# A change to a kernel

A Trainium2 kernel in raw Bass. Each change is traced through the code before it is run; then its result is given, and at the end why.

## The inputs

From the reference program:

~~~python
D_MODEL = 2048
BATCH = 1
SEQ = 256
DEPTH = 2
N_A = DEPTH // 2
N_B = DEPTH - N_A
SSM_WIDTH = D_MODEL
SSM_GROUP = 16
SSM_GROUPS = SSM_WIDTH // SSM_GROUP
SSM_STATE = 64
N_HEADS = 16
N_KV = 4
HPG = N_HEADS // N_KV
HEAD_DIM = D_MODEL // N_HEADS
ATT_WIDTH = N_HEADS * HEAD_DIM
N_BRANCH = 3
CMP_LEN = 32
CMP_STRIDE = 16
SEL_LEN = 64
SEL_TOPK = 16
WINDOW = 512
WIN_QBLOCK = 128
SEL_QCHUNK = 32
SEL_BONUS = 1e3
NEG = -1e30
EPS = 1e-6
DEPTH_2 = 1
GDN_HEADS = 8
GDN_HEAD_DIM = 128
GDN_WIDTH = GDN_HEADS * GDN_HEAD_DIM
GDN_CONV = 4
GDN_CHUNK = 64
MOBA_HEADS = 8
MOBA_HEAD_DIM = 128
MOBA_WIDTH = MOBA_HEADS * MOBA_HEAD_DIM
MOBA_BLOCK = 256
MOBA_TOPK = 3
MOBA_Q_CHUNK = 16
REL_BUCKETS = 32
REL_MAX_DIST = 2048
D_FF = ((8 * D_MODEL // 3 + 255) // 256) * 256
PROJ_SPLITS = (GDN_WIDTH,) * 4 + (GDN_HEADS,) * 2 + (MOBA_WIDTH,) * 3 + (D_MODEL,) * 2
D_PROJ = sum(PROJ_SPLITS)
RMS_EPS = 1e-6
NEG_INF = -1e30
_drawn_inputs = setup_inputs
def setup_inputs(seed=0):
    out = dict(first_inputs(seed))
    for name, value in second_inputs(seed + 1).items():
        if name != "x":
            out[name + "_2"] = value
    return out
def setup_inputs(seed=0):
    import zlib
    import numpy as np
    out = dict(_drawn_inputs(seed))
    spreads = {}
    factors = {'norm_g': 8.0,
     'mod_b': 8.0,
     'ssm_lam_re': 8.0,
     'ssm_b_glu': 8.0,
     'kv_norm_g': 8.0,
     'kv_mod_b': 8.0,
     'cmp_pe': 8.0,
     'cmp_b1': 8.0,
     'cmp_b2': 26.499,
     'q_norm_w_2': 6.084,
     'k_norm_w_2': 5.703}
    for name, (base, spread) in spreads.items():
        noise = np.random.default_rng([zlib.crc32(name.encode()), seed]).standard_normal(out[name].shape)
        drawn = base * np.exp(spread * noise) if base else spread * noise
        out[name] = __import__('jax').numpy.asarray(drawn.astype(out[name].dtype))
    for name, factor in factors.items():
        out[name] = (out[name] * factor).astype(out[name].dtype)
    return out
~~~

## The kernel

This version passes the check below. Parts that the changes do not touch are left out, as marked.

~~~python
import math
from contextlib import ExitStack
import numpy as np
import concourse.bass as bass
import concourse.mybir as mybir
F32 = mybir.dt.float32
ALU = mybir.AluOpType
ACT = mybir.ActivationFunctionType
AX_X = mybir.AxisListType.X
ds = bass.ds
P = 128
T = 256
TT = T // P
D = 2048
KD = D // P
QUARTER = KD // 4
RING = 4
SLOT_COLS = 256
SLOT = KD * SLOT_COLS
# ... lines 20 to 24 left out
GH, CH = 8, 64
# ... lines 26 to 41 left out
for _name, _n in COLS:
    COL[_name] = (sum(n for _, n in COLS[:len(COL)]), _n)
NCOLS = sum(n for _, n in COLS)
CONSTS = [("ident", 128), ("causal", 256), ("cum", 128), ("same", 128), ("decay_neg", 128),
          ("strict", 64), ("cmp_neg", 30), ("cmp_one", 30), ("iota", 256)]
CON = {}
# ... lines 48 to 64 stand in the diff
LBASE = {n: sum(c for _, c in LATE[:k]) for k, (n, _) in enumerate(LATE)}
LCOUNT = dict(LATE)
LSLOTS = sum(c for _, c in LATE)
EARLY = sum(n for _, n in ORDER)
SPLIT = {"zc": range(8), "o": range(1, 8), "ga": range(1, 8), "gb": range(4), "gb2": range(4),
         "bra": range(1, 8), "brb": (1, 2, 3, 5, 6), "out2": range(1, 8)}
SPLITS = [(n, k) for n, _ in LATE if n in SPLIT for k in SPLIT[n]]
# ... lines 72 to 75 left out
def build(nc, t):
    ctx = ExitStack()
    with ctx:
        def sb(name, shape):
            return ctx.enter_context(nc.sbuf_tensor(name, shape, F32))
        def sem(name):
            return ctx.enter_context(nc.semaphore(name))
        ring = sb("ring", [P, RING, SLOT])
        xT = sb("xT", [P, KD, T])
        hT = sb("hT", [P, KD, T])
        arena = sb("arena", [P, 6 * 4096])
# ... lines 87 to 93 left out
        w_gate = sb("w_gate", [P, KD, 48])
        w_beta = sb("w_beta", [P, KD, 16])
# ... lines 96 to 100 left out
        mod = sb("mod", [P, 128])
        gain = sb("gain", [P, KD])
        rstd = sb("rstd", [P, T])
        small = sb("small", [P, 328])
        bank = [ctx.enter_context(nc.psum_tensor(f"bank{k}", [P, 512], F32)) for k in range(RING)]
        aux = ctx.enter_context(nc.psum_tensor("aux", [P, 2048], F32))
        def B(k, lo=0, n=4096):
            return arena[:, 4096 * k + lo:4096 * k + lo + n]
        def tiles(ap):
            return ap.rearrange("p (j n) -> p j n", n=T)
        def col(name, lo=0, n=None):
            o, m = COL[name]
            return cols[:, o + lo:o + lo + (m - lo if n is None else n)]
# ... lines 114 to 116 left out
        ident = cst("ident")
        def A(k, lo=0, n=512):
            return aux[:, 512 * k + lo:512 * k + lo + n]
# ... lines 120 to 123 left out
        SH0, SC0, GT0, KSH, KSC, SH1, SC1, GT1 = (mod[:, 16 * k:16 * k + 16] for k in range(8))
        cols_in = sem("cols_in")
        x_in = sem("x_in")
        x_again = sem("x_again")
        params_in = sem("params_in")
        weights_in = [sem(f"weights_in{k}") for k in range(RING)]
        products = sem("products")
        slot_free = [sem(f"slot_free{k}") for k in range(RING)]
        acc_ready = sem("acc_ready")
        acc_used = sem("acc_used")
        c_ready = sem("c_ready")
# ... lines 135 to 141 stand in the diff
        h_ready = sem("h_ready")
        x_ready = sem("x_ready")
        stored = sem("stored")
        def wait_free(eng, n, r):
            eng.wait_ge(slot_free[n % RING], r + n // RING + 1)
        def wait_landed(eng, n, r):
            eng.wait_ge(weights_in[n % RING], 16 * r + 16 * (n // RING + 1))
        def load(sp, n, r, src):
            dst, from_ = src
            wait_free(sp, n, r)
# ... lines 152 to 159 stand in the diff
                    for x, (n, r) in enumerate(mod_slots(name, i, p)):
                        load(sp, n, r, mod_src(i, 2 * PAIRS[name] + 2 * p + x))
                for p in range(2):
                    for k in (2 * p, 2 * p + 1):
                        n, r = place(name, i, k)
                        load(sp, n, r, src(i, k))
                        if k % 2 == 0:
                            rows(p)
        def tiles_of(name, count=SLOT):
            view = t["t_" + name]
            def src(i, k):
                from_ = view[k:k + 1] if isinstance(i, int) and i == 0 else view[ds(4 * i + k, 1)]
                return (lambda slot: slot[:, 0:count]), from_.rearrange("o p n -> (o p) n")
            return src
        def steps(eng, name, body, count=None):
            count = DENSE[name] if count is None else count
            if count // 4 > 1:
                with eng.Fori(0, count // 4) as i:
                    for k in range(4):
                        body(i, k)
            else:
                for k in range(count - count % 4):
                    body(0, k)
            for k in range(count - count % 4, count):
                body(0, k)
# ... lines 185 to 190 stand in the diff
            wait_landed(pe, n, r)
            wait_free(pe, n, r)
            return n % RING
        def dense(pe, name, act, kd=KD, ready=None):
            def body(i, k):
                s = slot_ready(pe, name, i, k)
                w = ring[:, s, :].rearrange("p (j n) -> p j n", n=SLOT_COLS)
                for f in range(2):
                    for j in range(kd):
                        if ready and k == 0 and f == 0 and j % ready[2] == 0:
                            pe.wait_ge(ready[0], ready[1] + j // ready[2] + 1)
                        last = nc.tensor.matmul(bank[s][:, T * f:T * f + T], w[:, j, P * f:P * f + P], act[:, j, :],
                                                start=j == 0, stop=j == kd - 1)
                last.then_inc(products, 1)
            if name not in TURNS:
                steps(pe, name, body)
                return
            pairs = DENSE[name] // 2
            for m in range(DENSE[name]):
                body(m // 4, m % 4)
# ... lines 211 to 216 stand in the diff
            for f in range(2):
                for j in range(KD):
                    if ready and f == 0 and j % QUARTER == 0:
                        pe.wait_ge(ready[0], ready[1] + j // QUARTER + 1)
                    last = nc.tensor.matmul(bank[s][:, T * f:T * f + T], w[:, j, P * f:P * f + P], act[:, j, :],
                                            start=j == 0, stop=j == KD - 1)
            last.then_inc(products, 1)
        def dense_piece(s, act, first, count):
# ... lines 225 to 229 left out
            if first + count == 2 * KD:
                last.then_inc(products, 1)
        def dense_rows(pe, name, act):
            def body(i, k):
# ... lines 234 to 239 left out
                last.then_inc(products, 1)
# ... lines 241 to 244 left out
        def mod_pair(dve, name, i, k):
# ... lines 246 to 260 left out
            for s in (s0, s1):
                nc.vector.nop().then_inc(slot_free[s], 1)
        def mod_columns(pe, name, i, k):
            def column(x, f):
                at = 512 * MOD_BANK[name] + 4 * k + 2 * x + f
                return aux[:, slice(8 * i + at, 8 * i + at + 1) if isinstance(i, int) else ds(8 * i + at, 1)]
            pe.wait_ge(acc_ready, 2 * i + TURNS[name] + k + 1)
            for x in range(2):
                for f in range(2):
                    last = nc.tensor.matmul(column(x, f), ACC[name][:, k % 2, x, P * f:P * f + P], ones[:, 0:1],
                                            start=True, stop=True)
            last.then_inc(acc_used, 1)
# ... lines 273 to 280 left out
            nc.vector.tensor_tensor(mod[:, at:at + 16], A(MOD_BANK[name], 0, 16), col("mod_b", at, 16), ALU.add)
            dve.drain()
        def mod_rows(n, out):
            w = ring[:, n % RING, :].rearrange("p (j n) -> p j n", n=SLOT_COLS)
            for a in range(KD // 4):
                for q in range(4):
                    j = 4 * a + q
                    last = nc.tensor.matmul(out[32 * q:32 * q + 32, :], c_act[:, j:j + 1].to_broadcast([P, 32]), w[:, j, :],
                                            start=a == 0, stop=a == KD // 4 - 1)
            last.then_inc(rows_ready_m, 1)
        def mod_row_columns(stage, dst):
            for f in range(2):
                last = nc.tensor.matmul(dst[:, f:f + 1], stage[:, P * f:P * f + P], sel[:], start=True, stop=True)
            last.then_inc(cols_ready, 1)
        def product_ready(act, name, i, k):
            act.wait_ge(products, 4 * i + PBASE[name] + k + 1)
            act.wait_ge(params_in, 16 * N_PARAMS)
            n, r = place(name, i, k)
            return n % RING
        def loop_wait(act, sem, value):
            act.wait_ge(sem, value)
            act.wait_ge(params_in, 16 * N_PARAMS)
        def drain_to(act, name, dst, func=ACT.Copy, scale=1.0):
            def body(i, k):
                s = product_ready(act, name, i, k)
                at = slice(2 * k, 2 * k + 2) if isinstance(i, int) else ds(8 * i + 2 * k, 2)
                nc.scalar.activation(dst[:, at, :], bank[s][:].rearrange("p (f n) -> p f n", f=2), func,
                                     scale=scale).then_inc(slot_free[s], 1)
            steps(act, name, body)
        def wait_drained(eng, name):
            n = BASE[name] + COUNT[name] - 1
            eng.wait_ge(slot_free[n % RING], n // RING + 2)
        SQUARES = {"out": (1, B(1), None), "o": (9, B(0), B(3)), "out2": (17, B(1), None)}
        def act_mean_square(act, sq):
            act.wait_ge(x_ready, 1)
            nc.scalar.activation(sq, xT[:].rearrange("p j n -> p (j n)"), ACT.Square).then_inc(sq_ready, 1)
            act_root(act, 0)
        def act_root(act, k):
            act.wait_ge(ms_ready, k + 1)
            nc.scalar.activation(rstd[:], A(0, 0, T), ACT.Sqrt, scale=1.0 / D, bias=eps[:]).then_inc(std_ready, 1)
# ... lines 321 to 341 left out
        SUMS = {"out": 1, "o": 2, "out2": 3}
# ... lines 343 to 350 left out
        def act_residual(act, name, dst, k):
            first, sq, sq_gain = SQUARES[name]
            o = COL["final_g"][0]
            def body(i, k):
# ... lines 355 to 360 left out
                nc.scalar.activation(to, from_, ACT.Copy).then_inc(slot_free[s], 1)
# ... lines 362 to 403 left out
        GAINED = {"o": B(5), "out2": B(3)}
        gained_ready = sem("gained_ready")
        def pe_ahead(pe, name, w, out):
            x, ready = tiles(GAINED[name]), 8 * (SUMS[name] - 2)
            pe.wait_ge(gained_ready, ready + 7)
            for tiles_, f in ((range(KD - 2), 0), (range(KD - 2), 1), (range(KD - 2, KD), 0), (range(KD - 2, KD), 1)):
                if f == 0 and tiles_[0]:
                    pe.wait_ge(gained_ready, ready + 8)
# ... lines 412 to 424 left out
        def dve_scaled_rows(dve, name, r):
            x = tiles(GAINED[name])
            for q in range(4):
                at = slice(QUARTER * q, QUARTER * q + QUARTER)
                nc.vector.tensor_tensor(hT[:, at, :], x[:, at, :], rep(r, QUARTER), ALU.mult).then_inc(h_ready, 1)
            dve.drain()
        def act_late_residual(act, name, dst, k):
# ... lines 432 to 441 left out
            for s in range(LCOUNT[name]):
                if s in SPLIT[name]:
                    late_keep(act, name, s)
                else:
                    late_drain(act, name, s, two_tiles(dst, s))
# ... lines 447 to 472 left out
        def dve_rstd(dve, k):
            dve.wait_ge(std_ready, k + 1)
            nc.vector.reciprocal(rstd[:], rstd[:])
            dve.drain()
        def dve_modulated(dve, dst, g, scale, shift, r=None, signal=True):
# ... lines 478 to 480 left out
            for q in range(4):
# ... lines 482 to 490 left out
                if signal:
                    last.then_inc(h_ready, 1)
            dve.drain()
        def dve_residual(dve, name, out, gate):
            def body(i, k):
# ... lines 496 to 498 left out
                dve.wait_ge(slot_free[n % RING], r + n // RING + 2)
# ... lines 500 to 527 left out
        def wait_early(eng, s):
            eng.wait_ge(slot_free[s], len(range(s, EARLY, RING)) + 1)
# ... lines 530 to 539 left out
        def late_load(sp, name, k, count=SLOT):
            n = LBASE[name] + k
            if n < LRING:
                wait_early(sp, (EARLY + n) % RING)
            else:
                sp.wait_ge(late_done, n - LRING + 1)
            sp.dma_start(late_raw[n % LRING][:, 0:count], t["t_" + name][k]).then_inc(late_in[n % LRING], 16)
        def late_stream(sp, name, first=0, last=None):
# ... lines 548 to 556 left out
        def late_plain(pe, name, k, act, first=0, count=None, ready=None, rows=False):
# ... lines 558 to 563 left out
            for x in range(first, end):
                f, j = x // kd, x % kd
                if ready and f == 0 and j % QUARTER == 0:
                    pe.wait_ge(ready[0], ready[1] + j // QUARTER + 1)
# ... lines 568 to 591 left out
        def late_split(pe, name, k, x, t_all, halves, first=0, count=None):
# ... lines 593 to 620 left out
        def late_keep(act, name, k):
            n, m = LBASE[name] + k, SPLIT_INDEX[name, k]
            loop_wait(act, late_first, m + 1)
            nc.scalar.copy(join_keep[n % 2], late_bank(n)[0][:, 0:P]).then_inc(late_kept, 1)
        def late_drain(act, name, k, to, func=ACT.Copy, scale=1.0, rows=False):
# ... lines 626 to 629 left out
        def late_act(act, name, k, x, func):
            act.wait_ge(params_in, 16 * N_PARAMS)
# ... lines 632 to 635 left out
        def dve_sums(dve, name, k, parts=(0, 1)):
# ... lines 637 to 639 left out
            if 0 in parts:
                if m == 0:
                    wait_early(dve, (EARLY + LRING) % RING)
# ... lines 643 to 657 left out
        def dve_join(dve, name, k, to):
            v, n, m = nc.vector, LBASE[name] + k, SPLIT_INDEX[name, k]
            one, two = late_bank(n)
            dst = to.rearrange("p f n -> p (f n)")
# ... lines 662 to 703 left out
        o_halves = four(hT[:].rearrange("p j n -> p (j n)"), 8)
        _flat = w_gate[:].rearrange("p j n -> p (j n)")
        h_halves = [con[:, P:9 * P].rearrange("p (j n) -> p j n", n=P),
                    [_flat.rearrange("p (j n) -> p j n", n=P), cmp_w2[:].rearrange("p a (j n) -> p (a j) n", n=P)],
                    h_quarters[0][1],
                    E[:, 1024:2048].rearrange("p (j n) -> p j n", n=P)]
# ... lines 710 to 716 stand in the diff
                             (small[64:128, 0:64], t["log_step"][1:2, :].to_broadcast([64, 64]))):
                sp.dma_start(dst, src).then_inc(cols_in, 16)
            for dst, src in ((con[:, 0:NCON], t["con"]), (xT[:], t["xT"])):
                sp.dma_start(dst, src).then_inc(x_in, 16)
# ... lines 721 to 728 stand in the diff
                sp.dma_start(dst, src).then_inc(params_in, 16)
        def act_start(act):
            for k in range(RING):
                act.nop().then_inc(slot_free[k], 1)
            act.wait_ge(cols_in, 48)
            nc.scalar.activation(c_act[:], col("c"), ACT.Silu).then_inc(c_ready, 1)
        def dve_start(dve):
            nc.vector.memset(ones[:], 1.0)
            nc.vector.memset(eps[:], EPS)
            dve.wait_ge(x_in, 32)
# ... lines 739 to 800 stand in the diff
        dt, mag, turns, c_re, c_im = (small[:, 64 * k:64 * k + 64] for k in range(5))
        mag2 = dt
# ... lines 803 to 811 left out
        bT_kept = sem("bT_kept")
# ... lines 813 to 823 left out
        k0_ready = sem("k0_ready")
# ... lines 825 to 834 left out
        def dve_ssm_params(dve):
# ... lines 836 to 884 left out
            v.tensor_tensor(t1, t2, c_im, ALU.mult)
            v.tensor_tensor(t4, t3, c_im, ALU.mult)
            v.tensor_tensor(t5, t2, c_re, ALU.mult)
            dve.drain()
            v.tensor_tensor(t6, t0, t1, ALU.subtract)
            v.tensor_tensor(t7, t4, t5, ALU.add)
# ... lines 891 to 897 stand in the diff
                v.tensor_tensor(g(re), g(x_re), bc(a_re, 2 * CG), ALU.mult)
# ... lines 899 to 904 stand in the diff
                dve.drain()
                v.tensor_tensor(im, im, tmp, ALU.add)
# ... lines 907 to 922 stand in the diff
                    at = slice(32 * (4 * b + k), 32 * (4 * b + k) + 32)
                    last = nc.tensor.matmul(A(2 + m, 32 * b, 32)[32 * k:32 * k + 32, :], BB[2 + m][:, at], c[:, at],
                                            start=True, stop=True)
            if b == SBLOCKS - 1:
# ... lines 927 to 933 stand in the diff
            dve.drain()
            nc.vector.tensor_tensor(K0, K0, A(3), ALU.subtract)
# ... lines 936 to 940 left out
        def act_trig(act, b):
# ... lines 942 to 950 left out
            nc.scalar.activation(COS[b % 2], COS[b % 2], ACT.Copy, scale=-2.0, bias=1.0).then_inc(trig_ready, 1)
# ... lines 952 to 959 left out
        def act_ssm(act):
            def finish(b):
                act.wait_ge(ysum_ready, b + 1)
                nc.scalar.activation(u_all[:, b, :], u_all[:, b, :], ACT.Gelu_apprx_tanh).then_inc(y_kept, 1)
            for b in range(SBLOCKS):
# ... lines 965 to 968 left out
                if b % 2:
                    i, k, n, m, row, turn = z_place(b)
# ... lines 971 to 978 stand in the diff
            nc.scalar.activation(B(1), B(1), ACT.Silu).then_inc(z_kept, 1)
        def pe_ssm(pe):
# ... lines 981 to 990 left out
            def outputs(b):
# ... lines 992 to 1000 left out
                for m, (c, z, r) in enumerate(((CA_RE, zc, 0), (CA_RE, zs, 1), (CA_IM, zs, 0), (CA_IM, zc, 1))):
                    for k in range(4):
                        rows, at = slice(32 * k, 32 * k + 32), 32 * (4 * b + k)
                        nc.tensor.matmul(y[rows, 1:P], c[:, at:at + 32], z[:, k, r, 0:P - 1], start=False, stop=m == 3)
                for m, (c, z, r) in enumerate(((C_RE, zc, 0), (C_RE, zs, 1), (C_IM, zs, 0), (C_IM, zc, 1))):
                    for k in range(4):
# ... lines 1007 to 1013 stand in the diff
                    outputs(b - 1)
# ... lines 1015 to 1020 left out
                if b % 2 == 0:
                    if m:
                        old, old_turn = row_place(m - 1)
                        wait_free(pe, old + RING, old_turn)
# ... lines 1025 to 1029 left out
            wait_free(pe, row + RING, turn)
            mod_row_columns(rstd[:], z_rows[:, 256 + 14:256 + 16])
        def dve_turns(dve, b):
            dve.wait_ge(turns_ready, b + 1)
            nc.vector.tensor_scalar(ROUNDED, PH, ROUND, ROUND, ALU.add, ALU.subtract).then_inc(rounded, 1)
        def dve_ssm(dve):
# ... lines 1036 to 1040 left out
            v.nop().then_inc(bu_used, 1)
            dve_turns(dve, 1)
            for b in range(SBLOCKS):
# ... lines 1044 to 1067 left out
                v.tensor_tensor(zc[:, :, 0, :], z[:, :, 0, :], co3, ALU.mult)
                v.scalar_tensor_tensor(zc[:, :, 1, :], z[:, :, 1, :], -1.0, co3, ALU.mult, ALU.mult)
# ... lines 1070 to 1076 stand in the diff
        def pool_ssm(pool):
            g = nc.gpsimd
            def turns_of(b):
# ... lines 1080 to 1086 left out
                g.tensor_tensor(PH, PH, ROUNDED, ALU.subtract).then_inc(frac_ready, 1)
            pool.wait_ge(angle_ready, 1)
            pool.wait_ge(x_in, 32)
            pool.wait_ge(h_ready, 4)
# ... lines 1091 to 1100 left out
        def act_glu(act):
            s_all = tiles(B(2))
            def body(i, k):
# ... lines 1104 to 1110 left out
                last.then_inc(slot_free[s], 1)
            steps(act, "glu", body)
        def dve_glu(dve):
            for s in range(DENSE["glu"]):
# ... lines 1115 to 1120 left out
                dve.wait_ge(slot_free[n % RING], r + n // RING + 2)
# ... lines 1122 to 1138 left out
        vg = W[:, 1024:1536].rearrange("p (b t n) -> p b t n", b=2, t=TT)
        vcg = W[0:NCMP, 1536:1664]
# ... lines 1141 to 1147 stand in the diff
        vc_kept = sem("vc_kept")
        gates_ready = sem("gates_ready")
# ... lines 1150 to 1170 left out
        def act_kv(act):
            drain_to(act, "kv", tiles(B(4)))
            def body(i, k):
                s = product_ready(act, "kvrow", i, k)
                nc.scalar.copy(v_row[:, k // 2, :, SLOT_COLS * (k % 2):SLOT_COLS * (k % 2) + SLOT_COLS],
                               bank[s][:].rearrange("p (t n) -> p t n", t=TT)).then_inc(slot_free[s], 1)
            steps(act, "kvrow", body)
        def dve_cmp_in(dve):
            wait_drained(dve, "kv")
# ... lines 1180 to 1185 left out
        def pe_cmp(pe):
            pe.wait_ge(cmp_ready, 1)
            for k in range(2):
# ... lines 1189 to 1194 left out
                last.then_inc(products, 1)
# ... lines 1196 to 1201 left out
        def act_cmp(act):
            for k in range(2):
                s = product_ready(act, "cmp", 0, k)
                nc.scalar.activation(hid[:, k, :], bank[s][:, 0:60], ACT.Gelu_apprx_tanh,
                                     bias=col("cmp_b1", k, 1)).then_inc(hid_act, 1)
                act.wait_ge(hid_act, k + 1)
                act.nop().then_inc(slot_free[s], 1)
            act.wait_ge(cmp_out, 1)
            nc.scalar.activation(kcT, A(1, 0, 60), ACT.Identity, bias=col("cmp_b2", 0, 1)).then_inc(kc_kept, 1)
        def dve_cmp(dve):
            dve.wait_ge(cmp_out, 1)
            nc.vector.tensor_tensor(vcr.rearrange("p (h d) -> p h d", h=KV),
# ... lines 1214 to 1219 stand in the diff
                    last = nc.tensor.matmul(A(3, T, T)[32 * q:32 * q + 32, :], w_gate[:, k, first:first + 32], hT[:, k, :],
                                            start=j == 0, stop=j == KD // 2 - 1)
# ... lines 1222 to 1230 left out
        def act_gates_raw(act):
            act.wait_ge(gates_summed, 1)
            nc.scalar.copy(gate_rows, A(3, T, T)).then_inc(gates_raw, 1)
# ... lines 1234 to 1244 left out
        def dve_zc(dve):
            nc.vector.tensor_tensor(gate_fold, ident[:, 0:64], ident[:, 64:128], ALU.add).then_inc(folds_ready, 1)
# ... lines 1247 to 1270 left out
        def act_attend(act):
# ... lines 1272 to 1281 left out
            for g in range(KV):
# ... lines 1283 to 1286 left out
                nc.scalar.copy(vcg, vcr[:, ds(P * g, P)]).then_inc(group_staged, 1)
# ... lines 1288 to 1355 left out
        def dve_attend(dve):
# ... lines 1357 to 1359 left out
            v.nop().then_inc(o_used, 1)
# ... lines 1361 to 1501 left out
        def act_final0(act):
            act.wait_ge(ms2_ready, 1)
            nc.scalar.activation(rstd2, rstd2, ACT.Sqrt, scale=1.0 / D, bias=eps[:]).then_inc(std_ready, 1)
# ... lines 1505 to 1709 left out
        def sp_solve(sp):
# ... lines 1711 to 1717 left out
            src = Ls.rearrange("h c j i -> (h c) (j i)")
            for c in range(4):
                dst = arena[:, 5 * 4096:6 * 4096]
                dst = bass.AP(tensor=dst.tensor, offset=dst[c:c + 1].offset, ap=[[dst.ap[0][0] * 4, 32], [1, 4096]])
                sp.dma_start(dst, src).then_inc(L_in, 16)
# ... lines 1723 to 1755 left out
        def act_scan(act):
            def body(h):
# ... lines 1758 to 1771 left out
                for c in range(NCH):
                    r = slice(CH * (c % 2), CH * (c % 2) + CH)
                    act.wait_ge(vnew_ready, NCH * h + c + 1)
                    nc.scalar.copy(VN[r], A(2, 0, P)[r]).then_inc(vnew_kept, 1)
# ... lines 1776 to 1782 left out
                nc.scalar.copy(o_all[:, ds(h, 1), :], o_bank.rearrange("p (o n) -> p o n", o=1)).then_inc(oh_kept, 1)
# ... lines 1784 to 1837 left out
        def dve_scan(dve):
            v = nc.vector
            v.nop().then_inc(oh_kept, 1)
# ... lines 1841 to 1912 left out
        def dve_norms(dve):
# ... lines 1914 to 1922 left out
            for s in range(2):
# ... lines 1924 to 1930 left out
                v.scalar_tensor_tensor(r, r, (q_scaled, col("k_norm"))[s], aux[:], ALU.mult, ALU.mult).then_inc(norm_used, 1)
# ... lines 1932 to 1935 left out
            v.scalar_tensor_tensor(x, x, col("o_norm"), aux[:], ALU.mult, ALU.mult).then_inc(norm_used, 1)
# ... lines 1937 to 1948 left out
        rel_in = sem("rel_in")
        rel_ready = sem("rel_ready")
# ... lines 1951 to 1959 stand in the diff
            sp.wait_ge(head_done, GH + 1)
# ... lines 1961 to 1967 left out
        def sp_bias(sp):
            sp.wait_ge(rel_out, 32)
            sp.wait_ge(norm_sums, 1)
            R = t["scratch_R"]
            sp.dma_start(B(2, 3072, 2 * P), t["flips"]).then_inc(bias_in, 16)
            for f, first, n in ((0, 0, P), (1, P, T)):
                src = bass.AP(tensor=R.tensor, offset=P - P * f, ap=[[1, P], [512, GH], [1, n]])
                sp.dma_start(bias[:, :, first:first + n], src).then_inc(bias_in, 16)
# ... lines 1976 to 1981 left out
        def act_bias(act):
            act.wait_ge(rel_ready, 1)
            nc.scalar.copy(by_dist[0], A(3, 0, T)[0:GH])
            nc.scalar.copy(by_dist[1], A(3, T, T)[0:GH]).then_inc(rel_kept, 1)
        def act_qkb(act):
            act.wait_ge(conv_ready, 6)
            for name, dst in (("qb", tiles(B(0, 0, 2048))), ("kb", tiles(B(0, 2048, 2048)))):
                for s in range(LCOUNT[name]):
                    late_drain(act, name, s, two_tiles(dst, s))
            for s in range(LCOUNT["vb"]):
                if s == 3:
                    act_bias(act)
                late_drain(act, "vb", s, vb_row[:, :, SLOT_COLS * s:SLOT_COLS * s + SLOT_COLS])
# ... lines 1995 to 2004 left out
        def act_moba(act):
            for u, (g, f) in enumerate(MB):
# ... lines 2007 to 2010 left out
                nc.scalar.copy(mPT[:, 0:512 * (f + 1)], aux[:, 1024:1024 + 512 * (f + 1)]).then_inc(pT_kept, 1)
# ... lines 2012 to 2113 left out
        HALF = KD // 2
# ... lines 2115 to 2146 left out
        def sp_ffn(sp):
            def load(n, from_, half=HALF):
                sp.dma_start(ffn_slot[n % FRING][:, 0:4 * half * P], from_).then_inc(f_in[n % FRING], 16)
# ... lines 2150 to 2204 left out
        def act_keep(act, pair, firsts, done):
            loop_wait(act, f_first, firsts)
            nc.scalar.copy(f_keep[pair][:, 0:P], bank[2 * pair][:, 0:P]).then_inc(f_kept, 1)
            loop_wait(act, f_done, done)
            nc.scalar.copy(f_keep[pair][:, P:2 * P], bank[2 * pair + 1][:, 0:P]).then_inc(f_kept, 1)
# ... lines 2210 to 2306 left out
        block = ctx.enter_context(nc.Block())
        @block.sync
# ... lines 2309 to 2319 stand in the diff
            stream(sp, "kvrow", tiles_of("kvrow"))
            stream(sp, "cmp", tiles_of("cmp"))
            stream_mixed(sp, "q", tiles_of("q"), mod_tiles)
# ... lines 2323 to 2339 left out
            for q in range(4):
                at = slice(QUARTER * q, QUARTER * q + QUARTER)
                sp.wait_ge(x_ready, 1 + 3 * 8 + QUARTER // 2 * (q + 1))
                sp.dma_start(t["out"][:, at, :], xT[:, at, :]).then_inc(stored, 16)
            sp.wait_ge(stored, 16 * 4)
        @block.tensor
# ... lines 2346 to 2352 stand in the diff
            pe_residual(pe, "out", tiles(B(2)), (glu_ready, 0, 2))
            dense(pe, "kv", tiles(B(0)), ready=(h_ready, 4, QUARTER))
            dense_rows(pe, "kvrow", tiles(B(0)))
            pe_cmp(pe)
            dense(pe, "q", hT, ready=(h_ready, 8, QUARTER))
# ... lines 2358 to 2364 left out
            for s in range(LCOUNT["gdn"]):
# ... lines 2366 to 2369 left out
                if s == AHEAD - 1:
                    pe.wait_ge(h_ready, 16)
# ... lines 2372 to 2420 left out
        def _(act):
            act_start(act)
# ... lines 2423 to 2430 stand in the diff
            act_kv(act)
            act_cmp(act)
            drain_to(act, "q", q_all, ACT.Copy, SCALE)
# ... lines 2434 to 2479 left out
        def _(pool):
# ... lines 2481 to 2486 left out
        def _(dve):
            dve_start(dve)
# ... lines 2489 to 2503 stand in the diff
            dve_cmp(dve)
            dve_mods(dve, "q")
            dve_zc(dve)
            dve_attend(dve)
            nc.vector.tensor_tensor(gain[:], col("final_g"), col("mix_g"), ALU.mult)
            dve_late_residual(dve, "o", tiles(B(1)), o_halves, tiles(B(2)), GT1, gain)
# ... lines 2510 to 2561 left out
def ring_tiles(x, w_qg, w_in, kv):
    def cut(w):
        return w.reshape(-1, P, w.shape[1] // SLOT_COLS, SLOT_COLS).transpose(2, 1, 0, 3).reshape(w.shape[1] // SLOT_COLS, P, -1)
    def part(w, first, name):
        return cut(w[:, first:first + SLOT_COLS * (COUNT | LCOUNT)[name]])
    z_first = D + 48
# ... lines 2568 to 2574 stand in the diff
        "q": cut(w_qg[:, 0:D]), "zc": part(w_qg, z_first, "zc"),
        "zs": zs.reshape(2, 4, 2, P, SLOT).swapaxes(0, 1).reshape(16, P, SLOT),
        "o": cut(x["nsa_w_o"][0]), "gdn": part(w_in, 0, "gdn"), "za": part(w_in, 3072, "za"),
        "qb": part(w_in, 4112, "qb"), "kb": part(w_in, 4112 + D // 2, "kb"), "vb": part(w_in, 6160, "vb"),
        "ga": part(w_in, 7184, "ga"), "gb": part(w_in, 9232, "gb"), "gb2": part(w_in, 9232 + D // 2, "gb2"),
        "bra": cut(x["w_branch_gdn_2"][0]), "brb": cut(x["w_branch_moba_2"][0]), "out2": cut(x["w_out_2"][0]),
# ... lines 2581 to 2583 left out
def lay_out(x):
# ... lines 2585 to 2602 left out
    kv = x["w_kv"].reshape(D, 6, 512)[:, [0, 1, 2, 4, 3, 5]].reshape(D, 3072)
# ... lines 2604 to 2622 left out
    out |= {"t_" + n: w for n, w in ring_tiles(x, w_qg, w_in, kv).items()}
# ... lines 2624 to 2639 left out
~~~

## The check

Each version is built for the chip and then run in the instruction-level simulator with its race detector on. The run must end, and the outputs must be finite and agree with the reference within bounds. A version can fail by a data race, a semaphore race, a deadlock, NaN or inf, wrong values, a read of memory that it has not written, or a refusal by the build. The simulator fills memory that was never written with NaN and refuses most reads of bytes that still belong to an earlier tile. The race detector takes semaphore waits and drains, with what follows from them, as order. Queue order serves between TensorE's matmuls and transposes, except in the row-tile case below; on another engine it does not order a compute instruction's write after an earlier compute instruction's read, whatever the distance. It also counts as data races, when nothing orders them, two engines on one PSUM bank and 32-partition quadrant, reads included; two matmuls from different row tiles of one tiling mode into one bank and quadrant; and two Pool instructions in which different Q7 cores both read or both write the same 16 partitions, the cores being counted from each operand's start partition. A wait on an engine's compute instruction covers its earlier compute instructions. Most reads of SBUF or PSUM bytes last written under another tensor's name are refused, padding included.

## Change 1, to the kernel above

~~~diff
--- before.py
+++ after.py
@@ -48,17 +48,18 @@
 for _name, _n in CONSTS:
     CON[_name] = (sum(n for _, n in CONSTS[:len(CON)]), _n)
 NCON = sum(n for _, n in CONSTS)
-ORDER = [("mod0", 16), ("u", 16), ("z", 16), ("glu", 16), ("out", 16), ("kv", 16), ("kvrow", 4),
+ORDER = [("mod0", 20), ("u", 8), ("z", 16), ("glu", 16), ("out", 16), ("kv", 16), ("kvrow", 4),
          ("cmp", 2), ("q", 16)]
 BASE = {}
 for _name, _n in ORDER:
     BASE[_name] = sum(n for _, n in ORDER[:len(BASE)])
 COUNT = dict(ORDER)
 MIXED = ("u", "z", "glu", "out", "kv", "q")
-DENSE = {n: 0 if n == "mod0" else c // 2 if n in MIXED else c for n, c in ORDER}
+DENSE = {n: 0 if n == "mod0" else 8 if n == "u" else c // 2 if n in MIXED else c for n, c in ORDER}
 PBASE = {n: sum(DENSE[m] for m, _ in ORDER[:k]) for k, (n, _) in enumerate(ORDER)}
 PAIRS = {"mod0": 0} | {n: 8 + 4 * k for k, n in enumerate(MIXED)}
 ROWS = ("mod0", "z")
+MOD0 = 16
 LATE = [("zc", 8), ("zs", 16), ("o", 8), ("gdn", 12), ("za", 4), ("qb", 4), ("kb", 4), ("vb", 4),
         ("ga", 8), ("gb", 4), ("gb2", 4), ("bra", 8), ("brb", 8), ("out2", 8)]
 LRING = 3
@@ -135,7 +136,6 @@
         sel_ready = sem("sel_ready")
         rows_ready_m = sem("rows_ready_m")
         cols_ready = sem("cols_ready")
-        mod_ready = sem("mod_ready")
         sq_ready = sem("sq_ready")
         ms_ready = sem("ms_ready")
         std_ready = sem("std_ready")
@@ -152,8 +152,39 @@
             sp.dma_start(dst(ring[:, n % RING, :]), from_).then_inc(weights_in[n % RING], 16)
         def stream(sp, name, src):
             steps(sp, name, lambda i, k: load(sp, BASE[name] + k, i, src(i, k)), COUNT[name])
-        def stream_mod0(sp, src):
-            steps(sp, "mod0", lambda i, k: load(sp, BASE["mod0"] + k, i, src(i, k)), COUNT["mod0"])
+        def mod0_slot(m):
+            q, x = m // QUARTER, m % QUARTER
+            return 5 * q + x, 8 * (x // 2) + 2 * q + x % 2
+        def whole(name, k):
+            return (lambda slot: slot[:, 0:SLOT]), t["t_" + name][k]
+        def stream_mod0(sp):
+            for q in range(4):
+                for m in range(QUARTER * q, QUARTER * q + QUARTER):
+                    n, tile = mod0_slot(m)
+                    load(sp, n, 0, whole("mod", tile))
+                load(sp, 5 * q + 4, 0, whole("uk", q))
+        U_ROOMS = [arena[:, 4096:8192], xT[:].rearrange("p j n -> p (j n)")]
+        u_in = [sem(f"u_in{q}") for q in range(2)]
+        u_drained = sem("u_drained")
+        def sp_u_rest(sp):
+            def dense_load(m):
+                if m == 0:
+                    sp.wait_ge(k0_ready, 1)
+                elif m == 1:
+                    sp.wait_ge(h_ready, 4)
+                else:
+                    sp.wait_ge(products, 4 + m - 1)
+                sp.dma_start(U_ROOMS[m % 2], t["t_u"][m]).then_inc(u_in[m % 2], 16)
+            def pair_load(p):
+                for x, (n, r) in enumerate(mod_slots("u", p // 2, p % 2)):
+                    load(sp, n, r, whole("mod", 2 * PAIRS["u"] + 2 * p + x))
+            dense_load(0)
+            pair_load(0)
+            dense_load(1)
+            pair_load(1)
+            for p in (2, 3):
+                dense_load(p)
+                pair_load(p)
         def stream_mixed(sp, name, src, mod_src):
             with sp.Fori(0, COUNT[name] // 8) as i:
                 def rows(p):
@@ -185,6 +216,8 @@
         def place(name, i, k):
             return (BASE[name] + 4 * (k // 2) + 3 * (k % 2), 2 * i) if name in MIXED else (BASE[name] + k, i)
         def mod_slots(name, i, k):
+            if name == "u":
+                return [(BASE[name] + 2 * k + x, i) for x in range(2)]
             return [(BASE[name] + 4 * k + (2 - x if name == "q" else 1 + x), 2 * i) for x in range(2)]
         def slot_ready(pe, name, i, k):
             n, r = place(name, i, k)
@@ -211,6 +244,43 @@
                 if m % 2 == 0 and m:
                     mod_columns(pe, name, (m // 2 - 1) // 2, (m // 2 - 1) % 2)
             mod_columns(pe, name, (pairs - 1) // 2, (pairs - 1) % 2)
+        def pe_u_slice(pe, q):
+            n = 5 * q + 4
+            wait_landed(pe, n, 0)
+            pe.wait_ge(h_ready, q + 1)
+            w = ring[:, n % RING, :].rearrange("p (j n) -> p j n", j=QUARTER)
+            for o in range(8):
+                for j in range(QUARTER):
+                    last = nc.tensor.matmul(bank[o // 2][:, T * (o % 2):T * (o % 2) + T], w[:, j, P * o:P * o + P],
+                                            hT[:, QUARTER * q + j, :], start=q == 0 and j == 0 and o % 2 == 0,
+                                            stop=q == 3 and j == QUARTER - 1 and o % 2 == 1)
+                if q == 3 and o % 2:
+                    last.then_inc(products, 1)
+                elif q < 3 and o == 7:
+                    last.then_inc(slot_free[n % RING], 1)
+                if q in TURNED:
+                    pe_transposed(pe, 8 * TURNED.index(q) + o)
+        def pe_u_rest(pe):
+            for m in range(4):
+                pe.wait_ge(u_in[m % 2], 16 * (m // 2 + 1))
+                pe.wait_ge(u_drained, m + 1)
+                w = U_ROOMS[m % 2].rearrange("p (j n) -> p j n", n=SLOT_COLS)
+                for f in range(2):
+                    for j in range(KD):
+                        last = nc.tensor.matmul(bank[m][:, T * f:T * f + T], w[:, j, P * f:P * f + P], hT[:, j, :],
+                                                start=j == 0, stop=j == KD - 1)
+                last.then_inc(products, 1)
+                if m:
+                    mod_columns(pe, "u", (m - 1) // 2, (m - 1) % 2)
+            mod_columns(pe, "u", 1, 1)
+        def act_u(act, first):
+            for m in range(first, first + 4):
+                act.wait_ge(products, m + 1)
+                if m == 3:
+                    act.nop().then_inc(slot_free[(BASE["u"] - 1) % RING], 1)
+                act.wait_ge(params_in, 16 * N_PARAMS)
+                nc.scalar.activation(u_all[:, 2 * m:2 * m + 2, :], bank[m % 4][:].rearrange("p (f n) -> p f n", f=2),
+                                     ACT.Copy).then_inc(u_drained, 1)
         def dense_slot(pe, name, i, k, act, ready=None):
             s = slot_ready(pe, name, i, k)
             w = ring[:, s, :].rearrange("p (j n) -> p j n", n=SLOT_COLS)
@@ -710,7 +780,7 @@
         bra_halves = four(hT[:].rearrange("p j n -> p (j n)")[:, 0:2048], 4)
         brb_halves = four(hT[:].rearrange("p j n -> p (j n)")[:, 2048:4096], 4)
         ZC_H, O_H, H_H, H_H3, BRA_H, BRB_H, OUT2_H = range(1, 8)
-        N_PARAMS = 5
+        N_PARAMS = 4
         def sp_start(sp):
             for dst, src in ((cols[:], t["cols"]),
                              (small[0:64, 0:64], t["log_step"][0:1, :].to_broadcast([64, 64])),
@@ -721,8 +791,7 @@
             for dst, name in ((RAW_RE, "b_re"), (RAW_IM, "b_im"), (C_RE, "ssm_c_re"), (C_IM, "ssm_c_im")):
                 sp.dma_start(dst, t[name]).then_inc(ssm_in, 16)
         def sp_params(sp):
-            for dst, src in ((w_gate[:].rearrange("p j n -> p (j n)"), t["w_gate"]),
-                             (w_beta[:].rearrange("p j n -> p (j n)"), t["w_beta"]),
+            for dst, src in ((w_beta[:].rearrange("p j n -> p (j n)"), t["w_beta"]),
                              (cmp_w2[:], t["cmp_w2"].rearrange("k a b -> a k b")),
                              (cmp_b2r, t["cmp_b2v"].to_broadcast([NCMP, P])),
                              (gdn_rows[:], t["gdn_rows"].to_broadcast([P, 16]))):
@@ -739,62 +808,61 @@
             nc.vector.reduce_sum(sel[:], ident.rearrange("p (a b) -> p a b", b=32)[:, :, 0], AX_X).then_inc(sel_ready, 1)
             dve.drain().then_inc(x_ready, 1)
         ROW_STAGE = [W[:, SLOT_COLS * k:SLOT_COLS * k + SLOT_COLS] for k in range(2)]
-        FIRST_TURNED = 8
+        TURNED = (1, 2)
+        MOD_ROWS = A(1, T, T)
         def pe_mod0(pe):
             pe.nop().then_inc(acc_used, 2)
             pe.wait_ge(c_ready, 1)
             pe.wait_ge(sel_ready, 1)
-            for n in range(COUNT["mod0"]):
-                if n > 1:
-                    wait_free(pe, n + RING - 2, 0)
-                wait_landed(pe, n, 0)
-                mod_rows(n, bank[n % 2][:, 0:SLOT_COLS])
-                if n:
-                    wait_free(pe, n + RING - 1, 0)
-                    mod_row_columns(ROW_STAGE[(n - 1) % 2], A(1, 2 * n - 2, 2))
-                if n >= FIRST_TURNED:
-                    for b in range(2):
-                        pe_transposed(pe, 2 * (n - FIRST_TURNED) + b)
-            wait_free(pe, n + RING, 0)
-            mod_row_columns(ROW_STAGE[n % 2], A(1, 2 * n, 2))
+            def columns(m):
+                n, tile = mod0_slot(m)
+                wait_free(pe, n + RING, 0)
+                mod_row_columns(ROW_STAGE[m % 2], A(1, 2 * tile, 2))
+            for q in range(4):
+                for m in range(QUARTER * q, QUARTER * q + QUARTER):
+                    n, _ = mod0_slot(m)
+                    wait_landed(pe, n, 0)
+                    mod_rows(n, MOD_ROWS)
+                    columns(m)
+                pe_u_slice(pe, q)
             pe.wait_ge(bT_kept, SBLOCKS)
         def act_mod0(act):
-            for n in range(COUNT["mod0"]):
-                if n > 1:
-                    act.wait_ge(cols_ready, n - 1)
-                act.wait_ge(rows_ready_m, n + 1)
-                nc.scalar.copy(ROW_STAGE[n % 2], bank[n % 2][:, 0:SLOT_COLS]).then_inc(slot_free[n % RING], 1)
-                if n >= FIRST_TURNED:
-                    for b in range(2):
-                        act_transposed(act, 2 * (n - FIRST_TURNED) + b)
-        def dve_mod0_bias(dve):
-            dve.wait_ge(cols_ready, COUNT["mod0"])
-            nc.vector.tensor_tensor(mod[:, 0:32], A(1, 0, 32), col("mod_b", 0, 32), ALU.add)
-            dve.drain()
-        def dve_norm0(dve):
-            nc.vector.scalar_tensor_tensor(gain[:], SC0, 1.0, col("norm_g", 0, 16), ALU.add, ALU.mult)
+            for q in range(4):
+                for m in range(QUARTER * q, QUARTER * q + QUARTER):
+                    if m > 1:
+                        act.wait_ge(cols_ready, m - 1)
+                    act.wait_ge(rows_ready_m, m + 1)
+                    nc.scalar.copy(ROW_STAGE[m % 2], MOD_ROWS).then_inc(slot_free[mod0_slot(m)[0] % RING], 1)
+                if q in TURNED:
+                    for b in range(8):
+                        act_transposed(act, 8 * TURNED.index(q) + b)
+        def dve_norm0(dve, q):
+            first = QUARTER * q
+            at = slice(first, first + QUARTER)
+            dve.wait_ge(cols_ready, QUARTER * q + QUARTER)
+            nc.vector.tensor_tensor(SH0[:, at], A(1, first, QUARTER), col("mod_b", first, QUARTER), ALU.add)
+            nc.vector.tensor_tensor(SC0[:, at], A(1, 16 + first, QUARTER), col("mod_b", 16 + first, QUARTER), ALU.add)
+            dve.drain()
+            nc.vector.scalar_tensor_tensor(gain[:, at], SC0[:, at], 1.0, col("norm_g", first, QUARTER), ALU.add, ALU.mult)
             x4 = xT[:].rearrange("p j (c s) -> p j s c", s=2)
             h4 = hT[:].rearrange("p j (s c) -> p j s c", s=2)
             r4 = rstd[:].rearrange("p (o c s) -> p o s c", o=1, s=2).to_broadcast([P, QUARTER, 2, P])
-            for q in range(4):
-                at = slice(QUARTER * q, QUARTER * q + QUARTER)
-                nc.vector.tensor_tensor(h4[:, at], x4[:, at], r4, ALU.mult)
-                dve.drain()
-                for j in range(QUARTER * q, QUARTER * q + QUARTER):
-                    last = nc.vector.tensor_scalar(hT[:, j, :], hT[:, j, :], gain[:, j:j + 1], SH0[:, j:j + 1],
-                                                   ALU.mult, ALU.add)
-                last.then_inc(h_ready, 1)
+            nc.vector.tensor_tensor(h4[:, at], x4[:, at], r4, ALU.mult)
+            dve.drain()
+            for j in range(first, first + QUARTER):
+                last = nc.vector.tensor_scalar(hT[:, j, :], hT[:, j, :], gain[:, j:j + 1], SH0[:, j:j + 1],
+                                               ALU.mult, ALU.add)
+            last.then_inc(h_ready, 1)
             dve.drain()
         u_all, z_all = tiles(B(0)), tiles(B(1))
-        hflat = hT[:].rearrange("p j n -> p (j n)")
         xflat = xT[:].rearrange("p j n -> p (j n)")
-        RAW_RE, RAW_IM = hflat[:, 0:2048], hflat[:, 2048:4096]
+        RAW_RE, RAW_IM = B(3, 0, 2048), B(3, 2048, 2048)
         BB = [arena[:, 2048 * k:2048 * k + 2048] for k in range(4)]
         BT = arena[:, 2 * 4096:4 * 4096].rearrange("p (b n) -> p b n", n=512)
         C_RE, C_IM, CA_RE, CA_IM = (arena[:, 4 * 4096 + 2048 * k:4 * 4096 + 2048 * k + 2048] for k in range(4))
         Z = [xflat[:, 1024 * k:1024 * k + 1024] for k in range(2)]
         MS, ZC = xflat[:, 2048:3072], xflat[:, 3072:4096]
-        ROUNDED = MS[:, 0:512]
+        ROUNDED = w_gate[:].rearrange("p j n -> p (j n)")[:, 0:512]
         ZS, K0, PH = E[:, 0:1024], E[:, 1024:1536], E[:, 1536:2048]
         NSIN = [W[:, 1024 * k:1024 * k + 512] for k in range(2)]
         COS = [W[:, 1024 * k + 512:1024 * k + 1024] for k in range(2)]
@@ -891,7 +959,7 @@
             dve.drain()
         def dve_ssm_matrices(dve):
             v = nc.vector
-            def scaled(re, im, x_re, x_im, a_re, a_im):
+            def scaled(re, im, x_re, x_im, a_re, a_im, between=None):
                 def g(x):
                     return x.rearrange("p (a n) -> p a n", n=2 * CG)
                 tmp = E[:]
@@ -899,6 +967,8 @@
                 v.tensor_tensor(g(tmp), g(x_im), bc(a_im, 2 * CG), ALU.mult)
                 v.tensor_tensor(g(im), g(x_im), bc(a_re, 2 * CG), ALU.mult)
                 dve.drain()
+                if between:
+                    between()
                 v.tensor_tensor(re, re, tmp, ALU.subtract)
                 dve.drain()
                 v.tensor_tensor(g(tmp), g(x_re), bc(a_im, 2 * CG), ALU.mult)
@@ -907,16 +977,17 @@
                 dve.drain()
             dve.wait_ge(ssm_in, 64)
             scaled(BB[0], BB[1], RAW_RE, RAW_IM, t6, t7)
-            scaled(BB[2], BB[3], RAW_RE, RAW_IM, c_re, c_im)
+            dve_rstd(dve, 0)
+            scaled(BB[2], BB[3], RAW_RE, RAW_IM, c_re, c_im, lambda: dve_norm0(dve, 0))
             v.nop().then_inc(bb_ready, 1)
             scaled(CA_RE, CA_IM, C_RE, C_IM, t3, t2)
         def pe_transposed(pe, b):
             pe.wait_ge(bb_ready, 1)
-            if b > 1:
-                pe.wait_ge(bT_kept, b - 1)
+            if b:
+                pe.wait_ge(bT_kept, b)
             at = slice(P * b, P * b + P)
             for m in range(4):
-                last = nc.tensor.transpose(bank[2 + b % 2][:, P * m:P * m + P], BB[m][:, at], ident)
+                last = nc.tensor.transpose(A(0, P * m, P), BB[m][:, at], ident)
             last.then_inc(bT_ready, 1)
             for m, c in ((0, C_RE), (1, C_IM)):
                 for k in range(4):
@@ -927,7 +998,7 @@
                 last.then_inc(k0_ready, 1)
         def act_transposed(act, b):
             act.wait_ge(bT_ready, b + 1)
-            nc.scalar.copy(BT[:, b, :], bank[2 + b % 2][:]).then_inc(bT_kept, 1)
+            nc.scalar.copy(BT[:, b, :], A(0)).then_inc(bT_kept, 1)
         def dve_k0(dve):
             dve.wait_ge(k0_ready, 1)
             nc.vector.tensor_copy(K0, A(2))
@@ -971,8 +1042,8 @@
                     s = product_ready(act, "z", i, k)
                     nc.scalar.copy(z_all[:, 2 * m:2 * m + 2, :],
                                    bank[s][:].rearrange("p (f n) -> p f n", f=2)).then_inc(slot_free[s], 1)
-                    act.wait_ge(rows_ready_m, COUNT["mod0"] + m + 1)
-                    act.wait_ge(cols_ready, COUNT["mod0"] + m)
+                    act.wait_ge(rows_ready_m, MOD0 + m + 1)
+                    act.wait_ge(cols_ready, MOD0 + m)
                     nc.scalar.copy(rstd[:], z_rows[:, 0:SLOT_COLS]).then_inc(slot_free[row % RING], 1)
             finish(SBLOCKS - 1)
             act.drain()
@@ -1007,7 +1078,7 @@
                         rows, at = slice(32 * k, 32 * k + 32), 32 * (4 * b + k)
                         last = nc.tensor.matmul(y[rows, P:2 * P], c[:, at:at + 32], z[:, k, r, :], start=m == 0, stop=m == 3)
                 last.then_inc(y_ready, 1)
-            wait_drained(pe, "u")
+            pe.wait_ge(u_drained, 8)
             inputs(0)
             for b in range(SBLOCKS):
                 if b:
@@ -1070,7 +1141,7 @@
                 dve.drain().then_inc(turned, 1)
             finish(SBLOCKS - 1)
         def dve_z_bias(dve):
-            dve.wait_ge(cols_ready, COUNT["mod0"] + 8)
+            dve.wait_ge(cols_ready, MOD0 + 8)
             at = 4 * PAIRS["z"]
             nc.vector.tensor_tensor(mod[:, at:at + 16], z_rows[:, 256:272], col("mod_b", at, 16), ALU.add)
             dve.drain()
@@ -1141,7 +1212,6 @@
         SS, PP, PT = B(5, 1024, 1024), B(5, 2048, 1024), B(5, 3072, 1024)
         mx, rc = small[:, 96:100], small[:, 100:104]
         cmp_ready = sem("cmp_ready")
-        hid_ready = sem("hid_ready")
         hid_act = sem("hid_act")
         cmp_out = sem("cmp_out")
         kc_kept = sem("kc_kept")
@@ -1214,6 +1284,7 @@
                                     A(2)[0:NCMP].rearrange("p (h d) -> p h d", h=KV),
                                     rep(cmp_b2r, KV), ALU.add).then_inc(vc_kept, 1)
         def pe_gates(pe):
+            pe.wait_ge(x_again, 32)
             for j in range(KD // 2):
                 for q in range(4):
                     k, first = j + KD // 2 * (q // 2), 16 * (q % 2)
@@ -1951,9 +2022,7 @@
         rel_kept = sem("rel_kept")
         rel_out = sem("rel_out")
         bias_in = sem("bias_in")
-        bias_ready = sem("bias_ready")
         qkb_ready = sem("qkb_ready")
-        yb_ready = sem("yb_ready")
         mix_ready = sem("mix_ready")
         mSS, mPP, mPT = W[:, 0:1024], W[:, 1024:2048], E[:, 0:1024]
         def sp_rel(sp):
@@ -2309,11 +2378,13 @@
         def _(sp):
             sp_start(sp)
             mod_tiles = tiles_of("mod")
-            stream_mod0(sp, mod_tiles)
+            stream_mod0(sp)
+            sp_u_rest(sp)
             sp_params(sp)
-            for name in ("u", "z", "glu"):
+            for name in ("z", "glu"):
                 stream_mixed(sp, name, tiles_of(name), mod_tiles)
             sp.wait_ge(y_kept, SBLOCKS)
+            sp.dma_start(w_gate[:].rearrange("p j n -> p (j n)"), t["w_gate"]).then_inc(x_again, 16)
             sp.dma_start(xT[:], t["xT"]).then_inc(x_again, 16)
             for name in ("out", "kv"):
                 stream_mixed(sp, name, tiles_of(name), mod_tiles)
@@ -2346,7 +2417,7 @@
         def _(pe):
             pe_mean_square(pe, B(2))
             pe_mod0(pe)
-            dense(pe, "u", hT, ready=(h_ready, 0, QUARTER))
+            pe_u_rest(pe)
             pe_ssm(pe)
             pe.wait_ge(y_kept, SBLOCKS)
             dense(pe, "glu", u_all)
@@ -2423,8 +2494,9 @@
             act_ssm_params(act)
             act_mean_square(act, B(2))
             act_mod0(act)
+            act_u(act, 0)
             act_trig(act, 0)
-            drain_to(act, "u", u_all)
+            act_u(act, 4)
             act_ssm(act)
             act_glu(act)
             act_residual(act, "out", tiles(B(3)), 1)
@@ -2489,15 +2561,15 @@
             dve_ssm_params(dve)
             dve.wait_ge(c_ready, 1)
             dve_ssm_matrices(dve)
-            dve_rstd(dve, 0)
+            for q in (1, 2):
+                dve_norm0(dve, q)
             dve_k0(dve)
-            dve_mod0_bias(dve)
-            dve_norm0(dve)
+            dve_norm0(dve, 3)
             dve_turns(dve, 0)
             dve_mods(dve, "u")
             dve_ssm(dve)
             dve_glu(dve)
-            dve.wait_ge(x_again, 16)
+            dve.wait_ge(x_again, 32)
             dve_residual(dve, "out", tiles(B(3)), GT0)
             dve_norm1(dve)
             dve_cmp_in(dve)
@@ -2568,7 +2640,8 @@
     zs = cut(w_qg[:, z_first + D:z_first + 3 * D])
     return {
         "mod": cut(np.concatenate([x["mod_w"][0], x["kv_mod_w"], x["mod_w"][1]], 1)),
-        "u": cut(x["ssm_w_in"][0][:, 0:D]), "z": cut(x["ssm_w_in"][0][:, D:2 * D]),
+        "uk": x["ssm_w_in"][0][:, 0:D // 2].reshape(4, 4, P, D // 2).transpose(0, 2, 1, 3).reshape(4, P, -1),
+        "u": cut(x["ssm_w_in"][0][:, D // 2:D]), "z": cut(x["ssm_w_in"][0][:, D:2 * D]),
         "glu": cut(x["ssm_w_glu"][0]), "out": cut(x["ssm_w_out"][0]),
         "kv": cut(kv[:, 0:D]), "kvrow": part(kv, D, "kvrow"),
         "cmp": x["cmp_w1"].reshape(2, CMP_LEN, P, P).transpose(0, 2, 1, 3).reshape(2, P, -1),
~~~

### Trace

1. Hunks in order.
   - ORDER: mod0 20 slots, u 8, so BASE["u"] = 20. DENSE["u"] stays 8, and MOD0 = 16.
   - mod_ready removed.
   - stream_mod0 is rewritten over slots 5q+x, with a "uk" tile at 5q+4. New names: U_ROOMS (B(1) and xT), u_in, u_drained, sp_u_rest.
   - mod_slots gets a "u" case.
   - New pe_u_slice (banks 0 to 3), pe_u_rest and act_u.
   - N_PARAMS becomes 4, and w_gate leaves sp_params.
   - pe_mod0, act_mod0 and dve_norm0 go quarter by quarter, with rows in aux bank 1.
   - RAW moves to B(3) and ROUNDED to w_gate.
   - scaled takes `between`. Transposes go to aux bank 0.
   - Waits on COUNT["mod0"] become MOD0. pe_ssm waits u_drained 8.
   - pe_gates waits x_again 32. Unused semaphores are removed.
   - SP, PE, ACT and DVE main orders change. Host arrays "uk" and "u" change.

2. Slot counts for mod0. `wait_free` asks for n // 4 + 1. Slot 0 is used by n = 0, 4, 8, 12, 16; n = 4 is the "uk" tile of q = 0. Loading n = 4 needs slot_free[0] >= 2: one from act_start, one from the ACT copy of m = 0. For n = 4, PE itself increments at o == 7, so n = 8 finds 3. Slot 3 is used by 3, 7, 11, 15, 19; n = 19 is the "uk" tile of q = 3, whose release is `act.nop().then_inc(slot_free[(BASE["u"] - 1) % RING], 1)` at m == 3, with 19 % 4 = 3. Each load follows the previous release, so the mixed increments are ordered.

3. Could slice accumulation lose sums? With q = 0, o = 0, j = 0, start clears all of bank 0's bits. o = 1 has no start, finds clear bits in columns 256 to 511 and overwrites. Quarters 1 to 3 never start, so they add. Between them the mod rows and transposes use aux only, so the PSUM zero region, which the Trainium skill gives as one bank by the written quadrants, leaves banks 0 to 3 alone.

4. Is aux bank 1 shared unsafely? mod_rows writes columns 256 to 511; ACT copies them; `wait_free(pe, n + RING, 0)` holds the column matmuls until that copy is done, for example n = 0 needs slot_free[0] >= 2. The column matmuls clear bits only after the rows group has ended. DVE reads columns in dve_norm0(q) after cols_ready 4q+4, and PE returns to this bank only after `pe.wait_ge(h_ready, q + 1)`, which that same norm signals later. No overlap.

5. Transposes into aux bank 0: b = 0 waits bb_ready, which comes after dve_rstd, hence after ACT read A(0, 0, T). For b = 1 the wait is bT_kept 1, and b = 15 waits 15. Two quarters of 8 give 16 blocks, matching `pe.wait_ge(bT_kept, SBLOCKS)`.

6. RAW at B(3) overlaps BT blocks 8 to 15. ACT writes those after bT_ready, after bb_ready, after the last scaled call that reads RAW. The squares in B(2) are read by PE before std_ready, which dve_rstd waits on. Both are ordered. Whether hidden lines 836 to 884 use B(3) is not shown.

7. Does the DVE reordering block? dve_norm0(0) runs inside the BB[2] call and needs cols_ready 4; PE's quarter 0 needs only c_ready, sel_ready, the weights and ACT. Quarter 1's transposes need bb_ready, posted after that norm. dve_k0 comes after norms 1 and 2 and waits for k0_ready from quarter 2. Norm 3 follows with cols_ready 16. PE's last slice then posts products 1 to 4 and the chain reaches act_u.

8. SP after stream_mod0, by hand.
   - dense_load(0) waits k0_ready and loads B(1), whose BB[2] and BB[3] readers are finished.
   - pair_load(0) loads n = 20 and 21, needing slot_free[0] and slot_free[1] >= 6: five users plus the first increment each, met by n = 16 and 17.
   - dense_load(1) waits h_ready 4 and loads xT, whose DVE readers are covered by that signal.
   - pair_load(1) loads n = 22 and 23. Slot 3 needs slot_free[3] >= 6, and the sixth is the ACT nop at m == 3.

9. ACT at that moment: `act_u(act, 0)`. For m = 0 it waits products >= 1, which PE posts, and then runs `act.wait_ge(params_in, 16 * N_PARAMS)`, that is 64, before the activation. The nop at m == 3 comes three trips later. Who increments params_in? The only printed incrementer is sp_params, with four DMAs of 16. The block calls `stream_mod0(sp)`, `sp_u_rest(sp)`, `sp_params(sp)` in this order. Before the change sp_params came directly after stream_mod0 and ahead of u, so ACT's wait could be met.

10. Close the cycle. ACT at m = 0 needs params_in 64. SP issues those loads only after sp_u_rest. SP stands in pair_load(1) at n = 23, needing slot_free[3] = 6 where 5 is posted. The sixth comes from ACT at m = 3, behind its wait at m = 0. Nothing else releases slot 3: PE's increment at o == 7 is conditioned on q < 3.

11. Would an earlier nop alone break it? No: `dense_load(2)` waits products >= 4 + 2 - 1 = 5. That is PE's rest tile m = 0, which waits `u_drained` >= 1, which is ACT's activation at m = 0, behind the same params_in wait. So a second cycle has the same root. PE, having posted products 4, sits on u_drained; DVE soon sits in its SSM work without inputs.

12. Remaining places, briefly. ROUNDED needs 512 of w_gate's 16 × 48 = 768 columns, and w_gate is loaded only after y_kept 16. pe_gates and DVE wait x_again 32, which two DMAs reach. "uk" reshapes to 4 × 4 × 128 × 1024 and gives [4, 128, 4096], which fits a SLOT of 4096. The xT reuse by Z and MS rests partly on left-out lines 1044 to 1067.

13. Weighing. The accumulation and PSUM sharing close on printed lines. The params_in cycle is independent of timing: ACT's first drain of u waits on loads that SP queues behind work needing that drain. No fault was found on the printed path before it. Forecast: the run stops with SP, ACT and PE waiting on each other.

Verdict before the run: it deadlocks (chance of passing: 3 in 100).

### Result

The version deadlocked.

~~~text
DeadlockException: Deadlock detected!
simulate(): machine quiescent with 43 timeline(s) still parked — deadlock:
  core 0 I-10677: parked on SemWait { wait: SyncWait { sync_type: semaphore, id: 103, ant_name: Some("params_in"), wait_mode: sem_ge_imm, wait_value: Some(64), wait_reg: None }, receive_overhead_ns: 8 }
  core 0 I-112: parked on SemWait { wait: SyncWait { sync_type: semaphore, id: 112, ant_name: Some("slot_free3"), wait_mode: sem_ge_imm, wait_value: Some(6), wait_reg: None }, receive_overhead_ns: 0 }
  core 0 I-12322: parked on SemWait { wait: SyncWait { sync_type: semaphore, id: 153, ant_name: Some("trig_ready"), wait_mode: sem_ge_imm, wait_value: Some(1), wait_reg: None }, receive_overhead_ns: 35 }
  core 0 I-12909: parked on SemWait { wait: SyncWait { sync_type: semaphore, id: 107, ant_name: Some("weights_in3"), wait_mode: sem_ge_reg, wait_value: None, wait_reg: Some("DVE_tmp_12866") }, receive_overhead_ns: 7 }
  core 0 I-1608: parked on SemWait { wait: SyncWait { sync_type: semaphore, id: 127, ant_name: Some("u_drained"), wait_mode: sem_ge_imm, wait_value: Some(1), wait_reg: None }, receive_overhead_ns: 29 }
[cut]
~~~

## Trying a fix

Steps 9 and 10 found this fault: I-10677 is the `act_u` wait for params_in 64, and I-112 is `pair_load(1)` waiting for slot_free3 to reach 6. I-1608 is u_drained 1 from step 11. Calling `sp_params` before `sp_u_rest` supplies the 64 first.

~~~diff
--- before.py
+++ after.py
@@ -2380,6 +2380,6 @@
             mod_tiles = tiles_of("mod")
             stream_mod0(sp)
+            sp_params(sp)
             sp_u_rest(sp)
-            sp_params(sp)
             for name in ("z", "glu"):
                 stream_mixed(sp, name, tiles_of(name), mod_tiles)
~~~

The four parameter loads give params_in 64 with no wait of their own, so ACT can drain m = 0 to 3, raise u_drained and post the nop that frees slot 3 for n = 23. The destinations are again written right after `stream_mod0`, as in the passing version, so little new risk comes from them. What remains is a second fault behind the deadlock, likely in left-out readers of xT, w_gate or x_again. Chance of passing: 77 in 100.

The patched version passed the check.

The run confirms that the deadlock is gone and that no second fault showed; the patched version was not run on a chip. The patch cures the cycle and gives up only the place of four parameter loads, now issued ahead of the rest of u. By the printed waits, a call of `sp_params(sp)` anywhere in `sp_u_rest` before `pair_load(1)` would also break it; that was not run. The forecast's second fault in left-out readers was a guess, and none appeared.

## Why change 1 failed

The deciding rule comes from the code: one in-order instruction stream cannot post what stands after its own unmet wait. Before the change, `sp_params(sp)` stood directly after `stream_mod0` and ahead of the loads of u, so ACT's wait rested on no drain of u.

A chip would hang too. The Trainium skill's page on debugging hangs lists unsatisfiable semaphore waits as a cause. Not run on a chip.

The trace in hindsight. The verdict of a deadlock was right. Steps 9 and 10 decided it, and their counts recompute, as does the second wait of step 11, `products` >= 5.

One clause of step 11 is likely false: "DVE soon sits in its SSM work without inputs". The message shows a parked wait on `weights_in3` through register `DVE_tmp_12866`, and the printed order puts `dve_mods(dve, "u")` before `dve_ssm(dve)`. DVE is therefore likely still in the mod pair whose slot 3 tile was never loaded; the body of `mod_pair` is left out.

Steps 6 and 12 left doubts on unprinted lines. The run of the patched version, which keeps those lines, raises no objection there in the simulator.

To carry over. When a sequence with its own waits is put ahead of another in one engine's instruction stream, list every semaphore that the later sequence posts and check that no engine needs it before releasing what the earlier one waits for.
